# A change to a kernel

A Trainium2 kernel in raw Bass. Each change is traced through the code before it is run; then its result is given, and at the end why.

## The inputs

From the reference program:

~~~python
D_MODEL = 1024
BATCH = 1
SEQ = 512
DEPTH = 1
HEAD_DIM = 64
ATT_WIDTH = D_MODEL // 2
RWKV_WIDTH = D_MODEL - ATT_WIDTH
ATT_HEADS = ATT_WIDTH // HEAD_DIM
RWKV_HEADS = RWKV_WIDTH // HEAD_DIM
MIX_WIDTH = ATT_WIDTH + RWKV_WIDTH
DILATED_PATTERNS = ((128, 1), (512, 4), (2048, 16))
DECAY_LORA = 64
AAA_LORA = 64
GATE_LORA = 128
SHIFT_WIDTH = 3 * RWKV_WIDTH + DECAY_LORA + AAA_LORA + GATE_LORA
IN_WIDTH = 3 * ATT_WIDTH + SHIFT_WIDTH
PEER_N_KEYS = 128
PEER_N_EXPERTS = PEER_N_KEYS * PEER_N_KEYS
PEER_HEADS = 8
PEER_KEY_DIM = 256
PEER_TOPK = 16
PEER_TOKEN_BLOCK = 128
NORM_EPS = 1e-6
LNX_EPS = 64e-5
MASK_VALUE = -1e30
RET_W = 3 * D_MODEL // 8
RET_HEADS = RET_W // HEAD_DIM
HGRN_W = 3 * D_MODEL // 8
HGRN_HEADS = HGRN_W // HEAD_DIM
HGRN_DK = HEAD_DIM
GLA_W = D_MODEL // 4
GLA_HEADS = GLA_W // HEAD_DIM
GLA_DK = HEAD_DIM // 2
GLA_QK = GLA_HEADS * GLA_DK
GLA_GATE_RANK = 16
GLA_TAU = 16.0
D_MIX = RET_W + HGRN_W + GLA_W
CHUNK = 64
ROPE_BASE = 10000.0
def setup_inputs(seed=0):
    out = dict(first_inputs(seed))
    for name, value in second_inputs(seed + 1).items():
        if name != "x":
            out[name + "_2"] = value
    return out
def setup_inputs(seed=0):
    import zlib
    import numpy as np
    out = dict(_drawn_inputs(seed))
    spreads = {}
    factors = {'norm1_g': 4.017,
     'q_norm_g': 8.0,
     'k_norm_g': 8.0,
     'w_decay_up': 6.894,
     'k_k': 3.93,
     'k_a': 3.237,
     'lnx_g': 8.0,
     'lnx_b': 8.0,
     'norm2_g': 8.0,
     'peer_w_query': 3.061,
     'peer_sub_keys1': 3.006,
     'peer_sub_keys2': 3.229,
     'peer_u': 3.38,
     'peer_v': 3.004,
     'norm_mix_2': 5.812,
     'norm_ffn_2': 6.405,
     'ret_norm_2': 8.0,
     'hgrn_norm_2': 8.0,
     'gla_ba_2': 8.0,
     'gla_norm_2': 8.0,
     'router_group_b_2': 8.0,
     'router_expert_b_2': 34.868,
     'norm_final_2': 8.861}
    for name, (base, spread) in spreads.items():
        noise = np.random.default_rng([zlib.crc32(name.encode()), seed]).standard_normal(out[name].shape)
        drawn = base * np.exp(spread * noise) if base else spread * noise
        out[name] = jnp.asarray(drawn.astype(out[name].dtype))
    for name, factor in factors.items():
        out[name] = (out[name] * factor).astype(out[name].dtype)
    return out
~~~

## The kernel

This version passes the check below. Parts that the changes do not touch are left out, as marked.

~~~python
from contextlib import ExitStack
import math
import numpy as np
import concourse.bass as bass
from concourse import mybir
ALU = mybir.AluOpType
ACT = mybir.ActivationFunctionType
AX = mybir.AxisListType
F32 = mybir.dt.float32
F32R = mybir.dt.float32r
I32 = mybir.dt.int32
U32 = mybir.dt.uint32
P = 128
S = 512
TT = S // P
D = 1024
KD = D // P
HD = 64
NEG_LOG_DECAY = math.exp(-0.5)
N_KEYS, PEER_HEADS, TOPK = 128, 8, 16
HK = PEER_HEADS * TOPK
N_EXPERTS, N_GROUPS, PER_GROUP, D_EXPERT = 32, 4, 8, 256
NR = N_GROUPS + N_EXPERTS
MOE_T = 64
MOE_EXTRA = 16
MOE_PAIRS = (N_EXPERTS + MOE_EXTRA) // 2
MOE_PLAIN = N_EXPERTS - MOE_EXTRA
# ... lines 28 to 45 left out
RC = 64
RLEVELS = [2, 4, 8, 16, 32]
MIX_LEVELS = [1, 2, 4, 8, 16, 32]
def constant_tables():
# ... lines 50 to 73 left out
    bias = np.stack([logs - slope * masked for slope in slopes])
# ... lines 75 to 100 left out
class Core:
    def __init__(self, nc, dram, ctx):
        self.nc, self.dram, self.ctx = nc, dram, ctx
        self.names = {}
        self.retired, self.cleared = [], []
        self.bank = [ctx.enter_context(nc.psum_tensor(f"bank{i}", [P, S], F32)) for i in range(8)]
    def sb(self, name, shape, dt=F32, ctx=None, side=None):
        n = self.names[name] = self.names.get(name, 0) + 1
        name = name if n == 1 else f"{name}_{n}"
        return (ctx or self.ctx).enter_context(self.nc.sbuf_tensor(name, shape, dt, side=side))
    def sems(self, ctx, *names):
        held = ExitStack()
        found = []
        for name in names:
            n = self.names[name] = self.names.get(name, 0) + 1
            found.append(held.enter_context(self.nc.semaphore(name if n == 1 else f"{name}_{n}")))
        ctx.callback(self.retire, found, held)
        return found if len(found) > 1 else found[0]
# ... lines 119 to 135 left out
        at = VEC_AT[name][0]
# ... lines 137 to 152 left out
        self.core, self.items, self.issued = core, items, 0
# ... lines 154 to 171 left out
def repeat(ap, n):
    return ap.unsqueeze(2).to_broadcast([ap.shape[0], ap.shape[1], n])
def tiled(ap, n):
    return ap.unsqueeze(1).to_broadcast([ap.shape[0], n, ap.shape[1]])
def allocate(core):
    nc = core.nc
    core.x = core.sb("x", [P, KD, S])
    core.vec = core.sb("vec", [P, NVEC])
    core.ident = core.sb("ident", [P, P])
    core.ones = core.sb("ones", [P, P])
    core.headones = core.sb("headones", [P, P])
    core.mod = core.sb("mod", [P, 12 * KD])
    core.gain = core.sb("gain", [P, 4 * KD])
    core.root = core.sb("root", [P, S])
    core.h_rows = nc.dram_tensor("h_rows_kept", (S, D), F32, kind="Internal").ap()
    core.x_kept = nc.dram_tensor("x_kept", (P, KD * S), F32, kind="Internal").ap()
    core.cond_kept = nc.dram_tensor("cond_kept", (1, D), F32, kind="Internal").ap()
    core.answered = nc.dram_tensor("answered", (2 * S, D), F32, kind="Internal").ap()
# ... lines 190 to 198 left out
class Modulation:
    FIRST, NEEDED, QUARTERS = 28, 16, 64
    def __init__(self, core, st):
        self.core, self.at, self.conds = core, {}, [None, core.sb("cond_2", [P, D], ctx=st)[:, :]]
        self.dotted, self.added = core.sems(st, "mod_dotted", "mod_added")
        self.parts_added, self.next = 0, 0
    def lend(self, st, first, last, slots):
        loaded = [self.core.sems(st, f"mod_loaded{i}") for i in range(len(slots))]
        for n in range(first, last):
            i, turn = (n - first) % len(slots), (n - first) // len(slots)
# ... lines 209 to 230 left out
        core = self.core
        dve.wait_ge(self.dotted, hi)
        at = VEC_AT["ada_b"][0]
# ... lines 234 to 246 left out
        self.core, self.made = core, 0
        flat_x = core.x[:, :, :].rearrange("p k t -> p (k t)")
        self.x, self.rows, self.cond = flat_x, [flat_x[:, i * D:i * D + D] for i in range(self.PLACES)], flat_x[:, self.PLACES * D:(self.PLACES + 1) * D]
        self.kept, self.back, self.cond_loaded, self.dotted, self.added = core.sems(st, "x_kept", "x_back", "cond_loaded", "later_dotted", "later_added")
# ... lines 251 to 287 left out
        core, lo, hi = self.core, self.FIRST, self.LAST
        at = VEC_AT["ada_b"][0]
# ... lines 290 to 294 left out
def stage_first(core, zr, qk, v, h, m, bias, bias_loaded):
    nc, ring, x, bank = core.nc, core.ring, core.x, core.bank
# ... lines 297 to 310 left out
    gain, shift, rms = core.gain[:, 0:8], core.mod[:, 0:8], core.root
    with ExitStack() as st:
# ... lines 313 to 325 left out
        in_loaded, c_loaded, c2_loaded, c_squashed, squared, summed, logged, inverted, scaled, shifted = core.sems(
# ... lines 327 to 330 left out
        stay_ready, gains_ready, copied, stayed, left, emptied = core.sems(
# ... lines 332 to 334 left out
        with nc.Block() as block:
# ... lines 336 to 376 left out
            def _(pe):
# ... lines 378 to 382 left out
                for c, (i, k) in enumerate(CHUNKS):
# ... lines 384 to 394 left out
                    for f in range(tiles):
                        mine = slice(f * P, f * P + P)
# ... lines 397 to 482 left out
                def scale(k):
                    dve.scalar_tensor_tensor(out=h[:, k, :], in0=x[:, k, :], scalar=gain[:, k:k + 1], in1=rms[:, :],
                                             op0=ALU.mult, op1=ALU.mult).then_inc(scaled, 1)
# ... lines 486 to 563 left out
def stage_project(core, first, plan, rhs, only_dve=False, norm=None, root=None, router=None, ahead=None, later=None, rest=None):
# ... lines 565 to 572 left out
    with ExitStack() as st:
        r_hi, r_lo = [core.sb(n, [P, KD, S], F32R, ctx=st) for n in ("rhs_hi", "rhs_lo")]
        w_hi, w_lo = [core.sb(n, [P, CH, S], F32R, ctx=st) for n in ("w_hi", "w_lo")]
        r_upper, r_split, w_upper, w_split, chunk_used, act_emptied, dve_emptied = core.sems(
            st, "r_upper", "r_split", "w_upper", "w_split", "chunk_used", "act_emptied", "dve_emptied")
        low_summed, high_summed = core.sems(st, "low_rows_summed", "high_rows_summed")
        bank_full, scaled, shifted, squared, summed, logged = core.sems(st, "bank_full", "norm_scaled", "shifted", "squared", "norm_summed", "logged")
# ... lines 580 to 597 left out
        with nc.Block() as block:
# ... lines 599 to 717 left out
            def _(pe):
# ... lines 719 to 744 left out
                if root is not None:
                    pe.wait_ge(dve_emptied, n_dve[0])
                    pe.wait_ge(low_summed, 3)
                    pe.matmul(core.bank[0][:, :], core.ones[:, :], rhs[:, 0, :], start=True, stop=False)
                    pe.wait_ge(high_summed, 3)
                    pe.matmul(core.bank[0][:, :], core.ones[:, :], rhs[:, 4, :], start=False, stop=True).then_inc(summed, 1)
                if router is not None:
                    router.score(pe, rhs, dve_emptied, sum(n_dve))
def copy_to(dest):
    def evac(eng, psum, f):
        d = dest(f)
        if eng.engine == mybir.EngineType.Activation:
            return eng.activation(d, psum, ACT.Copy)
# ... lines 758 to 760 left out
def attention_bias(core, st):
    lent = core.ring.slots[:, 1:3, :].rearrange("p r n -> p (r n)")
    return ([lent[:, j * TT * S:(j + 1) * TT * S].rearrange("p (i t) -> p i t", i=TT) for j in range(BIASES)],
            core.sems(st, *[f"bias_loaded{j}" for j in range(BIASES)]))
def stage_attention(core, qk, v, att, m, bias, bias_loaded):
    nc, bank = core.nc, core.bank
    HEADS, SCORES = 8, 4
    GROUPS = [(p, i) for p in range(HEADS // 2) for i in range(TT)]
    UNITS = [(2 * p + h, i) for p, i in GROUPS for h in range(2)]
# ... lines 770 to 784 stand in the diff
                core.clear_used(sp)
                sp.dma_start(core.cond_kept, m.conds[1][0:1, :]).then_inc(cond_kept, 16)
                for h in range(BIASES, HEADS):
                    earlier = h - BIASES
                    sp.wait_ge(biased, PAIR * (earlier // 2) + PAIR - 1 + earlier % 2)
                    sp.dma_start(bias[h % BIASES], core.dram["att_bias"][h, :, :, :]).then_inc(bias_loaded[h % BIASES], 16)
                for j in range(BIASES):
                    sp.wait_ge(bias_loaded[j], 16 * len(range(j, HEADS, BIASES)))
                sp.wait_ge(cond_kept, 16)
            @block.tensor
            def _(pe):
                def scores(g):
                    p, i = GROUPS[g]
                    if g >= 2:
                        pe.wait_ge(biased, 2 * g - 2)
                    for h, part in ((0, 0), (1, 1), (0, 1), (1, 0)):
                        at = i * P + part * HD
                        mm = pe.matmul(score_bank(2 * g + h)[half_rows(part), :], qk[half_rows(h), p, at:at + HD], qk[half_rows(h), 4 + p, :],
                                       start=True, stop=True)
                    mm.then_inc(scored, 1)
                def turn(u):
                    pe.wait_ge(raised, u + 1)
                    if u >= 2:
                        pe.wait_ge(copied, u - 1)
# ... lines 809 to 855 stand in the diff
                    if u >= SCORES:
                        dve.wait_ge(turned, u - SCORES + 1)
                    dve.tensor_tensor(score[:, u % SCORES, :], score_bank(u)[:, :], bias[h % BIASES][:, i, :], ALU.add).then_inc(biased, 1)
# ... lines 859 to 889 stand in the diff
    for name, n in VEC_COLS:
        flat = a[name].reshape(-1)
        if name in ("q_norm_g", "k_norm_g"):
# ... lines 893 to 915 left out
def build(nc, dram, out):
    with ExitStack() as ctx:
        core = Core(nc, dram, ctx)
# ... lines 919 to 925 left out
        core.ring = WeightRing(core, [in1[i] for i in IN1_ORDER] + cuts(dram["w_out"], [512] * 2)
                               + cuts(dram["w_query"], [512] * 4) + [in2[i] for i in IN2_ORDER] + [None]
                               + cuts(dram["w_out2"], [512] * 2))
        allocate(core)
        mixed = core.sb("mixed", [P, KD, S])
# ... lines 931 to 933 left out
def first_block(core, first, mixed):
    with ExitStack() as held:
        m = Modulation(core, held)
        with ExitStack() as st:
            zr = core.sb("zr", [P, 14, S], ctx=st)
            with ExitStack() as s2:
                qk = core.sb("qk", [P, KD, S], ctx=s2)
                v = core.sb("v", [P, TT, S], ctx=s2)
                bias, bias_loaded = attention_bias(core, s2)
# ... lines 943 to 957 left out
def stage_rwkv_scan(core, zr, sig, a, kk, sel, restart, mixed, m):
    nc, bank = core.nc, core.bank
    R, K, V = 0, 4, 8
    ROUNDS, NC, NL = 8, S // RC, len(RLEVELS)
    PAIRS = ROUNDS // 2
    lam = NEG_LOG_DECAY
    UNITS, OPENING = 2 * ROUNDS, 6
    M_FIRST, M_LAST = m.FIRST, m.QUARTERS // 2
    units_of_level = lambda l: range(8 + 2 * l, min(10 + 2 * l, UNITS))
    with ExitStack() as st:
# ... lines 968 to 981 left out
        ahat, y0, u_sb, states, gain = own[14:19]
# ... lines 983 to 1014 left out
        half_rows = lambda j: slice(HD * j, HD * j + HD)
        units = lambda ap: ap.rearrange("p (u t) -> p u t", t=RC)
# ... lines 1017 to 1041 left out
        with nc.Block() as block:
# ... lines 1043 to 1065 left out
            def _(dve):
# ... lines 1067 to 1121 left out
                def chain(n, hs):
# ... lines 1123 to 1126 left out
                    mine = slice(c * RC, c * RC + RC)
# ... lines 1128 to 1305 left out
            def _(act):
# ... lines 1307 to 1336 left out
                def raise_unit(u):
                    act.wait_ge(unit_full, u + 1)
                    act.activation(rates_of_unit(u), unit_bank(u)[:, :], ACT.Tanh, scale=0.5,
                                   bias=half_bias[:, u % 2, 4 * (u // 2 % 2) + u // 4:4 * (u // 2 % 2) + u // 4 + 1]).then_inc(unit_raised, 1)
# ... lines 1341 to 1414 left out
            def _(pe):
                def turn(n, j):
                    f = pair_of(n)
                    src = (zr[:, V + f, :], alpha, beta, kappa)[j]
                    if j >= 1:
                        pe.wait_ge(ops_dve, 3 * n + j)
                    if n >= 1:
                        if j == 2:
                            pe.wait_ge(end_out, 2 * n)
                        elif j == 3:
                            pe.wait_ge(gain_out, n)
                    for c in range(NC):
                        for h in range(2):
                            mm = pe.matmul(chunk(bank[TURN_BANK[j]], c, h), chunk(src, c, h), core.ident[half_rows(h), half_rows(h)], start=True, stop=True)
                    mm.then_inc(turned, 1)
# ... lines 1430 to 1625 left out
def stage_residual(core, first, src, gate, router=None, later=None):
# ... lines 1627 to 1634 left out
class TopKeys:
    LOWEST = -3.0e38
    PARTS = 16
# ... lines 1638 to 1648 left out
        self.at = core.sb("topk_at", [P, 2, TOPK], U32, ctx=st)
        self.pos = core.sb("topk_pos", [P, TOPK], U32, ctx=st)
        self.part = core.sb("topk_part", [P, 2, TOPK], U32, ctx=st)
        self.den = core.sb("gate_den", [P, 1], ctx=st)
    def part_of_head(self, dve, g, part):
        t, h = divmod(g, PEER_HEADS)
        mine = slice(h * TOPK, h * TOPK + TOPK)
# ... lines 1656 to 1719 left out
        elif part == 12:
            settled()
            flat_part = self.partf.rearrange("p a k -> p (a k)")
            do(dve.tensor_tensor(self.pick, repeat(flat_part, TOPK), tiled(self.iota[:, :], 2 * TOPK), ALU.is_equal))
        elif part == 13:
            settled()
            do(dve.tensor_tensor(p4, p4, self.atf.unsqueeze(2).to_broadcast([P, 2, TOPK, TOPK]), ALU.mult))
        elif part == 14:
# ... lines 1728 to 1730 left out
            do(dve.tensor_reduce(self.den[:, :], self.near, AX.X, ALU.add))
        elif part == 15:
# ... lines 1733 to 1735 left out
            do(dve.reciprocal(self.den[:, :], self.den[:, :]))
            settled()
            dve.tensor_copy(self.idx[:, t, mine], self.expert).then_inc(self.head_ready, 1)
            dve.tensor_scalar(self.gates[:, t, mine], self.near, self.den[:, :], None, ALU.mult).then_inc(self.head_ready, 1)
    def raised(self, act, g):
        act.wait_ge(self.near_ready, g + 1)
        act.activation(self.near, self.near, ACT.Exp).then_inc(self.near_raised, 1)
def query_units():
# ... lines 1744 to 1752 stand in the diff
    return units, early
def stage_peer(core, first, mixed):
    nc, bank, x, ring = core.nc, core.bank, core.x, core.ring
    h2 = mixed
    DEPTH, AHEAD = 8, 2
    OWN, LENT = 7, 2
    SWITCH = 17 * OWN
    HEADS = TT * PEER_HEADS
    N = TT * HK
    ROWS_AT = (84, 94)
    gate2 = core.mod[:, 40:48]
    gain, shift = core.gain[:, 8:16], core.mod[:, 24:32]
    units, EARLY = query_units()
    at_unit = {unit: u for u, unit in enumerate(units)}
    NB, PARTS = 6, 8
    unit_bank = lambda u: bank[2 + u % NB]
    steps = [(u, part) for u in range(EARLY, len(units)) for part in range(PARTS if units[u][0] in ("q0", "q3") else 1)]
    LAST = 116
    begin = lambda n: -(-len(steps) * min(n, LAST) // LAST)
    ended = {u: n for n in range(LAST) for u, _ in steps[begin(n):begin(n + 1)]}
# ... lines 1773 to 1778 stand in the diff
    with ExitStack() as st:
        idx = core.sb("expert_idx", [P, TT, HK], U32, ctx=st)
        gates = core.sb("expert_gate", [P, TT, HK], ctx=st)
        keys = core.sb("peer_keys", [P, 2 * N_KEYS], ctx=st)
        iota = core.sb("iota16", [P, TOPK], ctx=st)
        scratch = core.sb("topk_scratch", [P, 4, S], ctx=st)
        own = core.sb("expert_rows", [P, OWN, 2 * D], ctx=st)
        hN = core.sb("h_rows", [P, 2, D], ctx=st)
# ... lines 1787 to 1799 left out
        added, root_column, table = work[:, 1548:1548 + P], work[:, 1676:1677], work[:, 1677:1680]
        first_squares = diag[:, :, :]
        later_squares = own[:, OWN - 3:OWN - 1, :].rearrange("p a d -> p (a d)")[:, 0:KD * (S - P)].rearrange("p (k t) -> p k t", t=S - P)
        gained, shift_placed, first_squared, later_squared, first_added, first_summed, later_summed, first_ranged, first_rooted, later_rooted = core.sems(
            st, "gained", "shift_placed", "first_squared", "later_squared", "first_added", "first_summed", "later_summed", "first_ranged", "first_rooted", "later_rooted")
        root_spread, head_scored, head_scaled = core.sems(st, "root_spread", "head_scored", "head_scaled")
        names = ["keys_loaded", "iota_loaded", "pool_gate", "scaled", "shifted", "slot_free", "dotted", "gelued", "weighed", "diagonal", "y_copied",
                 "y_turned", "x_added", "bank_full", "act_emptied", "squared", "norm_summed", "rooted", "gelu_loaded", "row_turned", "row_copied"]
        (keys_loaded, iota_loaded, pool_gate, scaled, shifted, slot_free, dotted, gelued, weighed, diagonal, y_copied, y_turned, x_added, bank_full,
         act_emptied, squared, summed, rooted, gelu_loaded, row_turned, row_copied) = core.sems(st, *names)
        topk = TopKeys(core, st, sc, idx, gates, scratch, iota)
# ... lines 1811 to 1846 left out
        with nc.Block() as block:
# ... lines 1848 to 1856 left out
            def _(pool):
# ... lines 1858 to 1863 left out
                pool.tensor_tensor(head_scores(1), head_scores(1), head_offset(1), ALU.add).then_inc(head_scored, 1)
                for n in range(N):
# ... lines 1866 to 1868 left out
                    if n == OWN - 1:
                        pool.wait_ge(act_emptied, at_unit[("raw_scores", 1, 0)] + 1)
                        pool.wait_ge(later_rooted, 2)
                    if n % TOPK == 0:
                        pool.wait_ge(topk.head_ready, 2 * (n // TOPK) + 2)
# ... lines 1874 to 1880 left out
                pool.wait_ge(pool_gate, N)
            @block.vector
            def _(dve):
                def invert_block(t):
                    dve.wait_ge(rooted, t + 1)
                    dve.reciprocal(core.root[:, t * P:t * P + P], core.root[:, t * P:t * P + P])
# ... lines 1887 to 1893 left out
                for k in range(KD):
                    dve.tensor_scalar(gx[:, k, 0:P], x[:, k, 0:P], gain[:, k:k + 1], None, ALU.mult).then_inc(gained, 1)
# ... lines 1896 to 1899 left out
                dve.reciprocal(core.root[:, 0:P], core.root[:, 0:P]).then_inc(first_rooted, 1)
                dve.wait_ge(iota_loaded, 16)
                dve.wait_ge(first_rooted, 1)
                u = at_unit[("raw_scores", 0, 0)]
                dve.wait_ge(act_emptied, at_unit[("offset", 0, 0)] + 1)
                dve.wait_ge(bank_full, u + 1)
                dve.scalar_tensor_tensor(out=head_scores(0), in0=shaped(u), scalar=root_column, in1=head_offset(0),
                                         op0=ALU.mult, op1=ALU.add).then_inc(head_scored, 1)
# ... lines 1908 to 1922 stand in the diff
                        dve.wait_ge(row_copied, 2 * (t - 1))
                    dve.wait_ge(arrived[slot_of(n)], landed[n])
                    if n >= DEPTH:
                        dve.wait_ge(gelued, n - DEPTH + 1)
# ... lines 1927 to 1934 stand in the diff
                    if t >= 1 and column == 5:
                        add_block(t - 1)
                    if t >= 1 and column == 64:
# ... lines 1938 to 1941 left out
            def _(act):
                def copy_block(t):
# ... lines 1944 to 1946 left out
                    for half in range(2):
                        act.activation(y[:, half * S:half * S + S], bank[2 * (t % 2) + half][:, :], ACT.Copy).then_inc(y_copied, 1)
                def root_block(t):
                    act.wait_ge(summed, t + 1)
                    act.activation(core.root[:, t * P:t * P + P], total[:, t * P:t * P + P], ACT.Sqrt, scale=1.0 / D, bias=1e-6).then_inc(rooted, 1)
                def square_block(t):
                    act.wait_ge(dotted, HK * (t + 1))
                    for half in range(2):
                        act.wait_ge(x_added, KD * t + 4 * half + 4)
                        ks = slice(4 * half, 4 * half + 4)
                        act.activation(squares(t)[:, ks, :], x[:, ks, t * P:t * P + P], ACT.Square).then_inc(squared, 1)
                def copy_rows(t, g):
                    act.wait_ge(row_turned, 2 * (t - 2) + g + 1)
                    act.activation(hN[:, t % 2, g * S:g * S + S], bank[7][:, :], ACT.Copy).then_inc(row_copied, 1)
                def copy_unit(u):
# ... lines 1962 to 1967 stand in the diff
                        return
                    if units[u] == ("raw_scores", 1, 0):
                        act.wait_ge(first_rooted, 1)
                        act.activation(head_scores(1), shaped(u), ACT.Identity, scale=root_column).then_inc(head_scaled, 1)
                        act.wait_ge(head_scaled, 1)
                        act.sem_inc(act_emptied, 1)
                        return
                    act.activation(dest(u), shaped(u), ACT.Copy).then_inc(act_emptied, 1)
                def square_later(half):
                    ks = slice(4 * half, 4 * half + 4)
                    act.activation(later_squares[:, ks, :], x[:, ks, P:S], ACT.Square, scale=D ** -0.5).then_inc(later_squared, 1)
                act.activation(first_squares, x[:, :, 0:P], ACT.Square, scale=D ** -0.5).then_inc(first_squared, 1)
                act.activation(table[:, 0:1], core.ones[:, 0:1], ACT.Sqrt)
                square_later(0)
                for u in range(EARLY):
                    if u == at_unit[("offset", 0, 0)]:
                        act.wait_ge(first_summed, 1)
# ... lines 1985 to 2009 stand in the diff
                for n in range(N):
                    (t, column), j = divmod(n, HK), n % DEPTH
                    if n % TOPK == 0:
                        act.wait_ge(topk.head_ready, 2 * (n // TOPK) + 2)
# ... lines 2014 to 2020 left out
                    act.activation(weight[:, j:j + 1], act_out[:, j:j + 1], ACT.Identity, scale=gates[:, t, column:column + 1]).then_inc(weighed, 1)
                    act.wait_ge(weighed, n + 1)
                    if n >= DEPTH:
                        act.wait_ge(slot_free, n - DEPTH + 1)
                    act.activation(diag[:, j, :], core.ident[:, :], ACT.Identity, scale=weight[:, j:j + 1]).then_inc(diagonal, 1)
# ... lines 2026 to 2033 stand in the diff
                        square_block(t - 1)
                    if t >= 1 and column == 49:
                        root_block(t - 1)
# ... lines 2037 to 2039 left out
                act.activation(dot[:, 0:1], core.ones[:, 0:1], ACT.Sqrt)
# ... lines 2041 to 2043 left out
            def _(pe):
                def turn_block(t):
                    pe.wait_ge(y_copied, 2 * t + 2)
                    for half in range(2):
                        if t >= 1:
                            pe.wait_ge(x_added, KD * (t - 1) + 4 * half + 4)
                        for k in range(4):
                            mm = pe.transpose(bank[4 + half][:, k * P:k * P + P], y[:, (4 * half + k) * P:(4 * half + k + 1) * P], core.ident[:, :])
                        mm.then_inc(y_turned, 1)
                def turn_rows(t, g):
                    if 2 * (t - 2) + g >= 1:
                        pe.wait_ge(row_copied, 2 * (t - 2) + g)
                    for j in range(4):
                        mm = pe.transpose(bank[7][:, j * P:j * P + P], h2[:, 4 * g + j, t * P:t * P + P], core.ident[:, :])
# ... lines 2058 to 2063 left out
                def first_query(u, part):
# ... lines 2065 to 2069 left out
                    for k in range(part % 2 * 4, part % 2 * 4 + 4):
                        pe.wait_ge(shifted, KD)
# ... lines 2072 to 2121 left out
                    pe.wait_ge(act_emptied, at_unit[("q3", tile, 0)] + 1)
# ... lines 2123 to 2126 left out
                def turn(u):
                    _, i, g = units[u]
                    pe.wait_ge(shifted, KD * (2 if i else 1))
                    for j in range(4):
                        mm = pe.transpose(unit_bank(u)[:, j * P:j * P + P], h2[:, 4 * g + j, i * P:i * P + P], core.ident[:, :])
                    return mm
# ... lines 2133 to 2193 left out
        stage_project(core, first, plan, mixed, norm=(core.gain[:, 16:24], core.mod[:, 48:56]), ahead=ahead, rest=rest)
# ... lines 2195 to 2215 left out
        self.core, self.zt, self.zg = core, zt, zg
# ... lines 2217 to 2222 left out
        self.turned = [mixed[:, i, :] for i in range(6)]
# ... lines 2224 to 2244 left out
        core, zg, keys, logs, low, u = self.core, self.zg, self.keys, self.logs, self.low, self.u
# ... lines 2246 to 2279 left out
        core, zg, zt, keys, logs, low, u, lb = self.core, self.zg, self.zt, self.keys, self.logs, self.low, self.u, self.lb
# ... lines 2281 to 2362 left out
        bank = self.core.bank
# ... lines 2364 to 2379 left out
def stage_mixer(core, zt, zg, v, mixed, lent, ahead, first, gate_tiles, rest):
    nc, bank = core.nc, core.bank
    NC, NL = S // RC, len(MIX_LEVELS)
    GATED, GLA, RET, UNITS = 3, 3, 4, 7
# ... lines 2384 to 2386 left out
    turn_bank = lambda g, n: bank[6] if g < GLA else bank[4 + n] if g < RET else bank[3]
# ... lines 2388 to 2391 left out
    with ExitStack() as st:
# ... lines 2393 to 2401 left out
        part = place[19:21]
# ... lines 2403 to 2420 left out
        SCORES = 7 * GATED + 14
# ... lines 2422 to 2427 left out
        half_rows = lambda j: slice(HD * j, HD * j + HD)
        quarter = lambda j: slice(32 * j, 32 * j + 32)
        units = lambda ap: ap.rearrange("p (u t) -> p u t", t=RC)
# ... lines 2431 to 2437 left out
        with nc.Block() as block:
# ... lines 2439 to 2463 left out
            def _(act):
# ... lines 2465 to 2517 left out
                for r in range(3):
                    spread = act.activation(by_column(dec[r]), tiled(ret_total[:, r, :], HD), ACT.Copy)
# ... lines 2520 to 2641 left out
                def scale(j):
                    row = mixed[:, ROWS[j], :]
                    name, i = GAINS[j]
                    dve.wait_ge(rms_raised, j + 1)
                    dve.wait_ge(gated, j + 1)
                    dve.scalar_tensor_tensor(out=row, in0=row, scalar=core.col(name, i), in1=sq[j], op0=ALU.mult, op1=ALU.mult).then_inc(scaled, 1)
# ... lines 2648 to 2828 left out
class Router:
    def __init__(self, core):
        self.core = core
        new = lambda name: core.ctx.enter_context(core.nc.semaphore(name))
        (self.loaded, self.zeroed, self.weighed, self.row_summed, self.square_summed, self.scored, self.scored_copied) = [
            new(name) for name in ("router_loaded", "router_zeroed", "router_weighed", "row_summed", "square_summed", "logits_scored", "scored_copied")]
        self.w_arrived = [new(f"expert_arrived{s}") for s in range(MOE_SLOTS)]
    def experts_semaphores(self):
        core = self.core
# ... lines 2838 to 2851 left out
        self.stored = [new(f"tile_stored{s}") for s in range(MOE_RING)]
# ... lines 2853 to 2855 left out
        core = self.core
        self.gain, self.shift = gain, shift
# ... lines 2858 to 2860 left out
        self.shifted = core.sb("router_shifted", [P, KD, NR], ctx=st)
# ... lines 2862 to 2867 left out
        self.table = core.sb("dispatch", [P, N_EXPERTS + MOE_EXTRA + P + MOE_PAIRS + 2 * TT + 1], ctx=st)
        self.to_jump = core.sb("to_jump", [P, N_EXPERTS], ctx=st)
        self.scores = core.sb("router_scores", [P, S], ctx=st)
# ... lines 2871 to 2911 left out
    def score(self, pe, squares, x_ready, last):
        x, weighted, ones = self.core.x, self.weighted, self.sum_column
# ... lines 2914 to 2936 left out
def pair_order():
    plain, mixed = MOE_PLAIN // 2, MOE_EXTRA
# ... lines 2939 to 2946 left out
    n, part = divmod(m, 2 * MOE_UNITS)
# ... lines 2948 to 2953 left out
    nc, bank, T, N = core.nc, core.bank, MOE_T, MOE_PAIRS
    r = router
    iota, earlier, table = r.iota, r.earlier, r.table
# ... lines 2957 to 2964 left out
        n, part = divmod(m, 2 * MOE_UNITS)
# ... lines 2966 to 2974 left out
        hN = core.sb("h_rows", [P, TT, D], ctx=st)
        root = core.sb("token_root", [P, TT], ctx=st)
        lg = core.sb("logits", [P, TT, NR], ctx=st)
        bias = core.sb("logit_bias", [P, NR], ctx=st)
# ... lines 2979 to 2985 left out
        at = core.sb("expert_at", [P, TT, 8], U32, ctx=st)
# ... lines 2987 to 3025 left out
        turned = lambda half: turned_bank[half][:, :].rearrange("p (k t) -> p k t", t=P)
        hidden = hid_bank[:, 0:NF * P].rearrange("p (f t) -> p f t", t=P)
        mine = lambda half: slice(half * T, half * T + T)
# ... lines 3029 to 3138 left out
                def turn(n, half):
                    if half == 0:
                        pe.wait_ge(r.t_arrived[n % MOE_RING], 16 * (n // MOE_RING + 1))
                    if n >= 1:
                        pe.wait_ge(r.tok_copied, 2 * (n - 1) + half + 1)
                    for k in range(HALF):
                        at = (half * HALF + k) * P
                        mm = pe.transpose(turned_bank[half][:, k * P:(k + 1) * P], tokens[:, n % MOE_RING, at:at + P], core.ident[:, :])
                    mm.then_inc(r.tile_turned, 1)
# ... lines 3148 to 3386 left out
                def scale(i):
                    dve.wait_ge(r.x_rooted, i + 1)
                    dve.reciprocal(rms[:, i, :], rms[:, i, :]).then_inc(r.x_inverted, 1)
                    dve.wait_ge(r.x_inverted, i + 1)
                    dve.wait_ge(r.x_gained, KD * (i + 1))
                    dve.tensor_tensor(buf[:, :, block_of(i)], buf[:, :, block_of(i)], tiled(rms[:, i, :], KD), ALU.mult).then_inc(r.x_scaled, 1)
# ... lines 3393 to 3412 left out
~~~

## The check

Each version is built for the chip and then run in the instruction-level simulator with its race detector on. The run must end, and the outputs must be finite and agree with the reference within bounds. A version can fail by a data race, a semaphore race, a deadlock, NaN or inf, wrong values, a read of memory that it has not written, or a refusal by the build. The simulator fills memory that was never written with NaN and refuses most reads of bytes that still belong to an earlier tile.

## Change 1, to the kernel above

~~~diff
--- before.py
+++ after.py
@@ -770,15 +770,16 @@
     N, PAIR = len(UNITS), 2 * TT
     with ExitStack() as st:
         score = core.sb("score", [P, SCORES, S], ctx=st)
-        probT = core.sb("probT", [P, 2, TT, P], ctx=st)
-        out_rows = core.sb("att_rows", [P, 2, PAIR, HD], ctx=st)
+        probT = core.sb("probT", [P, SCORES, TT, P], ctx=st)
         top = core.sb("top", [P, N], ctx=st)
         den = core.sb("den", [P, N], ctx=st)
-        scored, biased, topped, raised, turned, copied, mixed, inverse, scaled, out_turned, stored, cond_kept = core.sems(
-            st, "scored", "biased", "topped", "raised", "turned", "copied", "att_mixed", "inverse", "scaled", "out_turned", "stored", "cond_kept")
+        scored, biased, topped, raised, turned, copied, mixed, inverse, scaled, spread, stored, cond_kept = core.sems(
+            st, "scored", "biased", "topped", "raised", "turned", "copied", "att_mixed", "inverse", "scaled", "inverse_spread", "stored", "cond_kept")
         half_rows = lambda h: slice(HD * h, HD * h + HD)
         score_bank = lambda u: bank[u % SCORES]
         turn_bank = lambda u: bank[4 + u % 2]
+        out_bank = lambda n: bank[6 + n % 2]
+        att_of = lambda n: att[:, n // 2, n % 2 * 2 * P:(n % 2 + 1) * 2 * P]
         with nc.Block() as block:
             @block.sync
             def _(sp):
@@ -809,47 +810,49 @@
                     for j in range(TT):
                         mm = pe.transpose(turn_bank(u)[:, j * P:j * P + P], score[:, u % SCORES, j * P:j * P + P], core.ident[:, :])
                     mm.then_inc(turned, 1)
-                def mix(u):
-                    h, i = UNITS[u]
-                    pe.wait_ge(copied, u + 1)
-                    if u % PAIR == 0 and u >= PAIR:
-                        pe.wait_ge(scaled, u // PAIR)
-                    at = u % PAIR * HD
+                def mix(g):
+                    p, i = GROUPS[g]
+                    pe.wait_ge(copied, 2 * g + 2)
+                    if g % 2 == 0 and g >= 4:
+                        pe.wait_ge(scaled, g // 2 - 1)
+                    at = g % 2 * P
                     for j in range(TT):
-                        mm = pe.matmul(bank[6][:, at:at + HD], probT[:, u % 2, j, :], v[:, j, h * HD:h * HD + HD], start=j == 0, stop=j == TT - 1)
+                        for h in range(2):
+                            mine = slice((2 * p + h) * HD, (2 * p + h) * HD + HD)
+                            mm = pe.matmul(out_bank(g // 2)[half_rows(h), at:at + P], v[:, j, mine], probT[:, (2 * g + h) % SCORES, j, :],
+                                           start=j == 0, stop=j == TT - 1)
                     mm.then_inc(mixed, 1)
-                def turn_out(p):
-                    pe.wait_ge(scaled, p + 1)
-                    if p >= 1:
-                        pe.wait_ge(stored, p)
-                    for i in range(TT):
-                        mm = pe.transpose(bank[7][:, i * P:i * P + P], out_rows[:, p % 2, 2 * i:2 * i + 2, :].rearrange("p h d -> p (h d)"), core.ident[:, :])
-                    mm.then_inc(out_turned, 1)
+                def spread_inverse(n):
+                    pe.wait_ge(inverse, n + 1)
+                    for g in (2 * n, 2 * n + 1):
+                        at = (2 + g % 2) * P
+                        for h in range(2):
+                            mm = pe.matmul(out_bank(n)[half_rows(h), at:at + P], den[:, 2 * g + h:2 * g + h + 1].to_broadcast([P, HD]), core.ident[:, :],
+                                           start=True, stop=True)
+                    mm.then_inc(spread, 1)
                 scores(0)
                 scores(1)
                 for g in range(len(GROUPS)):
-                    for h in range(2):
-                        u = 2 * g + h
-                        turn(u)
-                        if h == 0 and g + 2 < len(GROUPS):
-                            scores(g + 2)
-                        if u >= 2:
-                            mix(u - 2)
-                    if g % TT == 2 and g >= TT:
-                        turn_out(g // TT - 1)
-                mix(N - 2)
-                mix(N - 1)
-                turn_out(HEADS // 2 - 1)
+                    turn(2 * g)
+                    if g + 2 < len(GROUPS):
+                        scores(g + 2)
+                    turn(2 * g + 1)
+                    if g >= 1:
+                        mix(g - 1)
+                    if g % 2 == 0 and g >= 2:
+                        spread_inverse(g // 2 - 1)
+                mix(len(GROUPS) - 1)
+                spread_inverse(len(GROUPS) // 2 - 1)
             @block.vector
             def _(dve):
-                def scale(p):
-                    dve.wait_ge(mixed, PAIR * (p + 1))
-                    if p >= 2:
-                        dve.wait_ge(out_turned, p - 1)
-                    mine = den[:, p * PAIR:(p + 1) * PAIR]
+                def invert(n):
+                    dve.wait_ge(raised, 4 * n + 4)
+                    mine = den[:, 4 * n:4 * n + 4]
                     dve.reciprocal(mine, mine).then_inc(inverse, 1)
-                    dve.wait_ge(inverse, p + 1)
-                    dve.tensor_tensor(out_rows[:, p % 2, :, :], bank[6][:, :].rearrange("p (u d) -> p u d", d=HD), repeat(mine, HD), ALU.mult).then_inc(scaled, 1)
+                def scale(n):
+                    dve.wait_ge(stored, n + 1)
+                    mine = att_of(n)
+                    dve.tensor_tensor(mine, mine, out_bank(n)[:, 2 * P:4 * P], ALU.mult).then_inc(scaled, 1)
                 for u, (h, i) in enumerate(UNITS):
                     dve.wait_ge(scored, u // 2 + 1)
                     dve.wait_ge(bias_loaded[h % BIASES], 16 * (h // BIASES + 1))
@@ -859,31 +862,36 @@
                     if u >= 1:
                         dve.wait_ge(biased, u)
                         dve.tensor_reduce(top[:, u - 1:u], score[:, (u - 1) % SCORES, :], AX.X, ALU.max, negate=True).then_inc(topped, 1)
-                    if u % PAIR == 3 and u >= PAIR:
-                        scale(u // PAIR - 1)
+                    if u % 4 == 1 and u >= 4:
+                        invert(u // 4 - 1)
+                        if u >= 8:
+                            scale(u // 4 - 2)
                 dve.wait_ge(biased, N)
                 dve.tensor_reduce(top[:, N - 1:N], score[:, (N - 1) % SCORES, :], AX.X, ALU.max, negate=True).then_inc(topped, 1)
-                scale(HEADS // 2 - 1)
+                invert(N // 4 - 1)
+                scale(N // 4 - 2)
+                scale(N // 4 - 1)
             @block.scalar
             def _(act):
                 def copy_turned(u):
                     act.wait_ge(turned, u + 1)
-                    if u >= 2:
-                        act.wait_ge(mixed, u - 1)
-                    act.activation(probT[:, u % 2, :, :], turn_bank(u)[:, :].rearrange("p (j t) -> p j t", j=TT), ACT.Copy).then_inc(copied, 1)
-                def store(p):
-                    act.wait_ge(out_turned, p + 1)
-                    act.activation(att[:, p, :], bank[7][:, :], ACT.Copy).then_inc(stored, 1)
+                    if u >= SCORES:
+                        act.wait_ge(mixed, u // 2 - 1)
+                    act.activation(probT[:, u % SCORES, :, :], turn_bank(u)[:, :].rearrange("p (j t) -> p j t", j=TT), ACT.Copy).then_inc(copied, 1)
+                def store(n):
+                    act.wait_ge(mixed, 2 * n + 2)
+                    act.wait_ge(spread, n + 1)
+                    act.activation(att_of(n), out_bank(n)[:, 0:2 * P], ACT.Copy).then_inc(stored, 1)
                 for u in range(N):
                     act.wait_ge(topped, u + 1)
                     act.activation(score[:, u % SCORES, :], score[:, u % SCORES, :], ACT.Exp, bias=top[:, u:u + 1],
                                    accum_out=den[:, u:u + 1]).then_inc(raised, 1)
                     if u >= 1:
                         copy_turned(u - 1)
-                    if u % PAIR == 6 and u >= PAIR:
-                        store(u // PAIR - 1)
+                    if u % 4 == 2 and u >= 4:
+                        store(u // 4 - 1)
                 copy_turned(N - 1)
-                store(HEADS // 2 - 1)
+                store(N // 4 - 1)
 def inputs_to_dram(inputs):
     a = {k: np.asarray(v) for k, v in inputs.items()}
     cols = []
@@ -1744,9 +1752,9 @@
     q0, s0 = lambda i: ("q0", i, 0), lambda i: ("s0", i, 0)
     q3, s3 = lambda tile: ("q3", tile, 0), lambda tile: ("s3", tile, 0)
     units = [(kind, h, 0) for h in range(2) for kind in ("raw", "offset", "raw_scores")]
-    units += [("turn", 0, 0), ("turn", 0, 1), q0(1), s0(1), q3(0), q3(1), s3(0), q3(2), s3(1)]
+    units += [("turn", 0, 0), ("turn", 0, 1), q0(1), s0(1)]
     early = len(units)
-    units += [q0(2), q3(3), s0(2), s3(2), q3(4), s3(3), q3(5), s3(4), q3(6), s3(5), q3(7), s3(6), q0(3), s3(7), q3(8), s0(3)]
+    units += [q0(2), s0(2), q3(0), q3(1), s3(0), q3(2), s3(1), q3(3), s3(2), q3(4), s3(3), q3(5), s3(4), q0(3), q3(6), s0(3), s3(5), q3(7), s3(6), q3(8), s3(7)]
     for tile in range(9, 2 * PEER_HEADS):
         units += [q3(tile), s3(tile - 1)]
     units += [s3(2 * PEER_HEADS - 1)] + [("turn", 1, g) for g in range(2)]
@@ -1773,6 +1781,8 @@
     last_of_item = [at_unit[("q3", 4 * i + 3, 0)] for i in range(4)]
     scored = lambda g: at_unit[("s0", g // 2, 0)] if g < PEER_HEADS else at_unit[("s3", 2 * (g % PEER_HEADS) + 1, 0)]
     slot_of = lambda n: n % OWN if n < SWITCH else (n - SWITCH) % (OWN + LENT)
+    first_parts = [[(1 + i // 15, i % 15 + 1) for i in range(30) if (2 * i // 5 if i < 15 else 6 + 2 * (i - 15) // 3) == n] for n in range(TOPK)]
+    SCALED_AT, RAISED_AT = 4, {3: 1, 12: 2}
     users = [[n for n in range(N) if slot_of(n) == j] for j in range(OWN + LENT)]
     earlier = {n: mine[i - 1] if i else None for mine in users for i, n in enumerate(mine)}
     landed = {n: 16 * (i + 1) for mine in users for i, n in enumerate(mine)}
@@ -1908,15 +1918,10 @@
                 dve.wait_ge(head_scored, 1)
                 for part in range(topk.PARTS):
                     topk.part_of_head(dve, 0, part)
-                dve.wait_ge(later_rooted, 2)
-                for k in range(KD):
-                    dve.scalar_tensor_tensor(out=h2[:, k, P:S], in0=x[:, k, P:S], scalar=gain[:, k:k + 1], in1=core.root[:, P:S],
-                                             op0=ALU.mult, op1=ALU.mult).then_inc(scaled, 1)
-                dve.wait_ge(head_scored, 2)
-                for part in range(topk.PARTS):
-                    topk.part_of_head(dve, 1, part)
                 for n in range(N):
                     (t, column), j = divmod(n, HK), n % DEPTH
+                    if n == 0:
+                        dve.wait_ge(act_emptied, at_unit[("turn", 0, 1)] + 1)
                     if column == 0 and t == 1:
                         dve.wait_ge(act_emptied, at_unit[("turn", 1, 1)] + 1)
                     if column == 0 and t >= 2:
@@ -1927,8 +1932,21 @@
                     u = rows[slot_of(n)][:, 0:D]
                     dve.scalar_tensor_tensor(out=u, in0=u, scalar=1.0, in1=hN[:, t % 2, :], op0=ALU.mult, op1=ALU.mult,
                                              accum_out=dot[:, j:j + 1]).then_inc(dotted, 1)
+                    for g, part in first_parts[n] if n < TOPK else ():
+                        if part == 1:
+                            if g == 1:
+                                dve.wait_ge(head_scored, 2)
+                            else:
+                                dve.wait_ge(act_emptied, scored(g) + 1)
+                        topk.part_of_head(dve, g, part)
+                    if SCALED_AT <= n < SCALED_AT + KD:
+                        k = n - SCALED_AT
+                        if k == 0:
+                            dve.wait_ge(later_rooted, 2)
+                        dve.scalar_tensor_tensor(out=h2[:, k, P:S], in0=x[:, k, P:S], scalar=gain[:, k:k + 1], in1=core.root[:, P:S],
+                                                 op0=ALU.mult, op1=ALU.mult).then_inc(scaled, 1)
                     g = n // TOPK + AHEAD
-                    if g < HEADS:
+                    if n >= TOPK and g < HEADS:
                         if n % TOPK == 0:
                             dve.wait_ge(act_emptied, scored(g) + 1)
                         topk.part_of_head(dve, g, n % TOPK)
@@ -1962,6 +1980,8 @@
                     act.wait_ge(bank_full, u + 1)
                     if u in last_of_item:
                         act.sem_inc(ring.used, 1)
+                    if units[u] == ("q3", 0, 0):
+                        act.wait_ge(head_scored, 2)
                     if units[u] == ("raw_scores", 0, 0):
                         act.wait_ge(head_scored, 1)
                         act.sem_inc(act_emptied, 1)
@@ -1985,25 +2005,18 @@
                         act.activation(root_column, bank[1][:, 0:1], ACT.Sqrt, bias=1e-6).then_inc(first_ranged, 1)
                         act.activation(core.root[:, 0:P], bank[1][:, P:2 * P], ACT.Sqrt, bias=1e-6).then_inc(first_ranged, 1)
                     if u == at_unit[("raw", 1, 0)]:
+                        act.activation(table[:, 1:2], core.ones[:, 0:1], ACT.Exp)
                         square_later(1)
                         for k in range(KD):
                             act.wait_ge(root_spread, k // 4 + 1)
                             act.activation(h2[:, k, 0:P], h2[:, k, 0:P], ACT.Identity, scale=gain[:, k:k + 1], bias=shift[:, k:k + 1]).then_inc(shifted, 1)
+                        topk.raised(act, 0)
                     if u == at_unit[("q0", 1, 0)]:
-                        act.activation(table[:, 1:2], core.ones[:, 0:1], ACT.Exp)
-                        topk.raised(act, 0)
                         act.activation(table[:, 2:3], core.ones[:, 0:1], ACT.Ln)
                         act.wait_ge(later_summed, 1)
                         act.activation(core.root[:, P:S], bank[0][:, 0:S - P], ACT.Ln, bias=1e-6).then_inc(later_rooted, 1)
                         act.wait_ge(later_rooted, 1)
                         act.activation(core.root[:, P:S], core.root[:, P:S], ACT.Exp, scale=-0.5).then_inc(later_rooted, 1)
-                    if u == at_unit[("q3", 0, 0)]:
-                        act.wait_ge(head_scored, 2)
-                        for k in range(KD):
-                            act.wait_ge(scaled, k + 1)
-                            act.activation(h2[:, k, P:S], h2[:, k, P:S], ACT.Identity, bias=shift[:, k:k + 1]).then_inc(shifted, 1)
-                    if u == at_unit[("s3", 0, 0)]:
-                        topk.raised(act, 1)
                         act.activation(act_out[:, 0:1], core.ones[:, 0:1], ACT.Gelu).then_inc(gelu_loaded, 1)
                     copy_unit(u)
                 act.wait_ge(gelu_loaded, 1)
@@ -2026,8 +2039,14 @@
                     for u in range(EARLY, len(units)):
                         if ended[u] + 2 == n:
                             copy_unit(u)
-                    if n // TOPK + AHEAD < HEADS and n % TOPK == 12:
+                    if n in RAISED_AT:
+                        topk.raised(act, RAISED_AT[n])
+                    if n >= TOPK and n // TOPK + AHEAD < HEADS and n % TOPK == 12:
                         topk.raised(act, n // TOPK + AHEAD)
+                    if SCALED_AT <= n < SCALED_AT + KD:
+                        k = n - SCALED_AT
+                        act.wait_ge(scaled, k + 1)
+                        act.activation(h2[:, k, P:S], h2[:, k, P:S], ACT.Identity, bias=shift[:, k:k + 1]).then_inc(shifted, 1)
                     if t >= 1 and column == 3:
                         copy_block(t - 1)
                     if t >= 1 and column == 17:
~~~

### Trace

1. Hunks, in diff order.
 - Attention allocation: `probT` goes from 2 to SCORES=4 slots, `out_rows` goes, `out_turned` becomes `spread`, `out_bank(n)` is bank 6 + n%2, `att_of` is new.
 - Attention PE: `mix(g)` per group writes transposed output; `spread_inverse(n)` writes 1/den to columns 256:512.
 - Attention DVE: `invert`, `scale` with in-place `att`.
 - Attention ACT: new `copy_turned` wait, `store(n)`.
 - PEER units: q3(0..2), s3(0..1) leave the early part; s0(2), q0(3), s0(3), s3(7) move.
 - PEER constants: `first_parts`, `SCALED_AT`, `RAISED_AT`.
 - PEER DVE: head 1 and the `h2` scaling move into the n loop.
 - PEER ACT: `head_scored` wait moves into `copy_unit`, Exp and head 0's raise move earlier, Gelu load moves earlier, head 1's raise and the shift move into the loop.

2. `mix` values and shapes. lhsT is `v[:, j, mine]` [128 keys, 64], rhs is `probT` [128 keys, 128 queries], so the output is [64, 128] at `half_rows(h)`. The layout is head-dim by token, which the removed transposes also gave. `att_of(n)`: n=0 gives pair 0 columns 0:256, n=5 gives pair 2 columns 256:512, n=7 gives pair 3 columns 256:512. Group g=2n has i=(n%2)*2, so columns match.

3. Do the interleaved h=0 and h=1 chains clear each other? Each has `start=j == 0` in one bank. The Trainium skill's PSUM page says a start clears the bank only over the quadrants written. Partitions 0-63 and 64-127 are separate quadrants, so each chain keeps its bits. Group 2n is complete before group 2n+1 starts, and the spread's start comes after both. Cleared bits leave data intact. All are K=128 matmuls, so no two row tiles meet in a bank.

4. `spread_inverse`: lhsT is a [P,1] column broadcast to 64, rhs the identity, so out[d,t] = den[t]. Unit 2g+h matches `accum_out=den[:, u:u + 1]`. Both operands are fp32 in SBUF. `scale` takes one PSUM input and one SBUF input, legal for VectorE.

5. Can bank 6 be rewritten too soon? mix(4) is the next writer after n=0 and waits `scaled` 1. scale(0) waits `stored` 1, and store(0) waits `mixed` 2 and `spread` 1. mix(14) waits `scaled` 6, which frees n=5, bank 7. ACT's read precedes DVE's read through `stored`, so no two engines share the bank.

6. `probT` reuse: unit 4 waits `mixed` 1, unit 6 waits `mixed` 2, unit 31 waits `mixed` 14 (groups 0..13, slots of unit 27 included). mix(g) waits `copied` 2g+2. The slots are covered.

7. Attention deadlock, first trips. PE g=2: turn(4), scores(4), turn(5), mix(1), spread_inverse(0), needing `raised` 6, `copied` 4, `inverse` 1. ACT reaches `raised` 6 at u=5, before store(0) at u=6. DVE inverts at u=5 after issuing topped 4, enough for `raised` 4. DVE u=9 needs `scored` 5 and `turned` 6, both from g=2, then `stored` 1.
 Last: mix(14) at g=15 needs scale(5) at DVE u=29; that needs store(5) at ACT u=26, needing mix(11) and spread(5) at g=12. `invert(6)` there needs `raised` 28 from ACT u=27, whose topped 28 is already issued. The tail runs invert(7), scale(6), scale(7), and the calls count 8, 8 and 8. No cycle.

8. PEER units. EARLY becomes 10. Every q3(0..8), s3(0..7), q0(2..3), s0(2..3) appears once; s3(x) stays after q3(x), s0 after q0. Steps total 164. q0(2) ends at index 7, n=4, and is copied at ACT n=6. s0(2) is index 8, PE n=5, so PE may stand there until ACT n=6. ACT n=6 is below DEPTH and needs no `slot_free`, so it proceeds.

9. Heads in time? g=6 is wanted at DVE n=64. s0(3) is index 78, n=55, copied at ACT n=57. g=4 at n=32 uses s0(2), copied at n=7. Item 0 is released with q3(3), before q0(3) in the order, so an item-3 load has its release ahead of it.

10. `first_parts`: head 1 gets parts 1-3, 4-5, 6-8, 9-10, 11-13, 14-15 at n=0..5; head 2 gets parts 1..15 over n=6..15. Part 0 is skipped. Does it issue work? Its body is left out; the printed lines show only that both waits moved to part 1. This stays open. Head 3 starts at n=16, so no head is missed.

11. Raises. ACT n=3 waits for head 1's `near_ready`; DVE can run through n=5 without `gelued` (DEPTH 8) and with slots 0..5 fresh. Part 14, which reduces `near`, sits at n=5. Head 2's raise is at ACT n=12, its part 14 at n=14; DVE n=14 needs `gelued` 7, already given. Pool's n=16 needs `head_ready` 4, from head 1 at n=5. Head 0's raise now sits at raw 1, after every shift and `square_later(1)` in that branch; head 0 needs units 0 and 1 and the `first_ranged` increments from ACT, already given. No cycle.

12. Shift in the loop. DVE n=4..11 scales k=0..7 after `later_rooted` 2, ACT at the same n waits `scaled` k+1. PE meets q3(0) at index 9, n=6. If it waits for all 16 shifts, ACT must reach n=11: it needs `slot_free` 4 and DVE n=11 uses slot 4, freed by PE n=4. That is available. Whether q3's own code waits on `shifted` is in left-out lines; `first_query` and `turn` carry such a wait inside themselves.

13. Waits removed with the old block. `hN` was protected through `later_rooted`; the new `turn(0,1)` wait at n=0 replaces it. `head_scored` 2 is retained in `copy_unit` for q3(0), and before head 1's part 1. q0(2)'s copy at ACT n=6 follows dotted 7, issued after DVE passed that wait. Pool's overwrite of slot 6 depends on the same ACT counters as before; the Exp write to `table` lies before `later_rooted` in ACT's strict FIFO queue.

14. No fault follows from the printed lines. The riskiest new access is PE's rewrite of an output bank by mix(g) while ACT and DVE drain it, closed by `pe.wait_ge(scaled, g // 2 - 1)`. Residual doubt lies in part 0 and q3's unseen `shifted` wait. The forecast is a pass.

Verdict before the run: it passes the check (chance of passing: 80 in 100).

### Result

The version passed the check. It also gave the right result on a Trainium2 chip.

## Why change 1 passed

A near version failed with a data race:

~~~text
RaceCondition: Single-core race (core 0)
READ(h_rows) without proper synchronization with prior op WRITE(h_rows) which is Activation instruction #539, but this READ is only synchronized with Activation instructions through #538.
Prior Instruction I-15223 : ACT Activation wait:S[bank_full_3]>=7 out=[dt.float32@h_rows_set:[[2048, 128], [1, 512]]] in=[dt.float32@bank2_set:[[512, 128], [1, 512]], 0, 1, 0] func=ActivationFunctionType.Copy  update:S[act_emptied_2]++1
[cut]
~~~

From that version to this one:

~~~diff
--- before.py
+++ after.py
@@ -1755,5 +1755,5 @@
     units += [("turn", 0, 0), ("turn", 0, 1), q0(1), s0(1)]
     early = len(units)
-    units += [q0(2), s0(2), q3(0), q3(1), s3(0), q3(2), s3(1), q3(3), s3(2), q3(4), s3(3), q3(5), s3(4), q3(6), s3(5), q3(7), s3(6), q0(3), s3(7), q3(8), s0(3)]
+    units += [q0(2), s0(2), q3(0), q3(1), s3(0), q3(2), s3(1), q3(3), s3(2), q3(4), s3(3), q3(5), s3(4), q0(3), q3(6), s0(3), s3(5), q3(7), s3(6), q3(8), s3(7)]
     for tile in range(9, 2 * PEER_HEADS):
         units += [q3(tile), s3(tile - 1)]
@@ -1783,5 +1783,5 @@
     slot_of = lambda n: n % OWN if n < SWITCH else (n - SWITCH) % (OWN + LENT)
     first_parts = [[(1 + i // 15, i % 15 + 1) for i in range(30) if (2 * i // 5 if i < 15 else 6 + 2 * (i - 15) // 3) == n] for n in range(TOPK)]
-    SCALED_AT, RAISED_AT = 4, {4: 1, 13: 2}
+    SCALED_AT, RAISED_AT = 4, {3: 1, 12: 2}
     users = [[n for n in range(N) if slot_of(n) == j] for j in range(OWN + LENT)]
     earlier = {n: mine[i - 1] if i else None for mine in users for i, n in enumerate(mine)}
@@ -1921,4 +1921,6 @@
                 for n in range(N):
                     (t, column), j = divmod(n, HK), n % DEPTH
+                    if n == 0:
+                        dve.wait_ge(act_emptied, at_unit[("turn", 0, 1)] + 1)
                     if column == 0 and t == 1:
                         dve.wait_ge(act_emptied, at_unit[("turn", 1, 1)] + 1)
~~~

The easiest break is DVE's first read of `hN`. The expert dot at n=0 takes `in1=hN[:, t % 2, :]`, whose two halves ACT copies from units ("turn", 0, 0) and ("turn", 0, 1), indices 6 and 7. The kernel before the change ran `dve.wait_ge(later_rooted, 2)` ahead of the loop. ACT gives those increments in the q0(1) branch, index 8, after both copies. The change moves that wait to n=4, behind the first dots. `dve.wait_ge(act_emptied, at_unit[("turn", 0, 1)] + 1)`, a wait for 8, now orders the read at n=0.

The near version lacks this wait. Its message names the writer: an ACT Copy from bank2 with `bank_full_3` >= 7. That is unit 6, since 2 + 6 % 6 = 2, the first half of row block 0. The reader is named only as READ(h_rows); likely it is DVE's dot at n=0. DVE was ordered only through ACT #538, likely by way of Pool's gather and head 1's scores.

The `RAISED_AT` and unit-order edits do not order this read. The rule comes from the message and the code: a reader on another engine needs a wait that covers the writing instruction itself. How often the unordered read would go wrong on a chip is not run.

The trace in hindsight. Step 13 decided it: `hN` "was protected through `later_rooted`; the new `turn(0,1)` wait at n=0 replaces it". It gave no numbers, and step 14 ranked the attention banks as riskier, yet the closing line is the right one. The recount holds: EARLY 10, 164 steps, q0(2) ending at n=4, s0(3) at index 78 and n=55, `mixed` 14 for unit 31, `scaled` 6 for mix(14). Steps 10 and 12 rested on left-out lines, for part 0 and for q3's wait on `shifted`; step 13's "follows dotted 7" also rests on an unprinted wait. The pass shows that none of these breaks this version, without showing what the hidden lines hold.

To carry over. When a block is moved into a later loop, list every buffer that its waits also ordered by way of the other engine's queue order, and find for each first reader a wait that covers the last write.
